# A change to a kernel

A Trainium2 kernel in raw Bass. Each change is traced through the code before it is run; then its result is given, and at the end why.

## The inputs

From the reference program:

~~~python
D_MODEL = 1024
BATCH = 1
SEQ = 1024
DEPTH = 1
DEC_BATCH = 1
DEC_SEQ = 64
PAST_LEN = 512
CHUNK = 64
HEAD_DIM = 64
A_HEADS = 8
A_KV = 2
IDX_HEADS = 4
IDX_DIM = 64
TOPK_MAX = 256
Q_BLOCK = 128
B_HEADS = 8
B_KV = 2
WINDOW = 128
W_CHUNKS = WINDOW // CHUNK
A_WIDTH = A_HEADS * HEAD_DIM
B_WIDTH = B_HEADS * HEAD_DIM
N_BUCKETS = 32
MAX_DISTANCE = 1024
EPS = 1e-6
NEG = -1e30
COL_NAMES = ('a_q', 'a_k', 'a_v', 'a_z', 'i_q', 'i_k', 'i_w', 'b_q', 'b_k', 'b_v', 'b_z', 'g_a', 'g_b')
COL_SIZES = (A_WIDTH, A_KV * HEAD_DIM, A_KV * HEAD_DIM, A_WIDTH, IDX_HEADS * IDX_DIM, IDX_DIM, IDX_HEADS,
             B_WIDTH, B_KV * HEAD_DIM, B_KV * HEAD_DIM, B_WIDTH, D_MODEL, D_MODEL)
IN_WIDTH = sum(COL_SIZES)
kernel_name = 'hybrid_dsa_swa_stream_step'
_drawn_inputs = setup_inputs
def setup_inputs(seed: int = 0) -> dict:
    key = jax.random.key(seed)
    ks = jax.random.split(key, 22)
    f32 = jnp.float32
    def nrm(k, shape, s=1.0):
        return s * jax.random.normal(k, shape, f32)
    wc = min(WINDOW, PAST_LEN)
    return {
        'x_prompt': nrm(ks[0], (BATCH, SEQ, D_MODEL)),
        'x_sample': nrm(ks[1], (DEC_BATCH, DEC_SEQ, D_MODEL)),
        'cache_a_k': nrm(ks[2], (DEPTH, DEC_BATCH, PAST_LEN, A_KV, HEAD_DIM)),
        'cache_a_v': nrm(ks[3], (DEPTH, DEC_BATCH, PAST_LEN, A_KV, HEAD_DIM)),
        'cache_a_ik': nrm(ks[4], (DEPTH, DEC_BATCH, PAST_LEN, IDX_DIM)),
        'cache_b_k': nrm(ks[5], (DEPTH, DEC_BATCH, wc, B_KV, HEAD_DIM)),
        'cache_b_v': nrm(ks[6], (DEPTH, DEC_BATCH, wc, B_KV, HEAD_DIM)),
        'c_prompt': nrm(ks[7], (BATCH, D_MODEL)),
        'c_sample': nrm(ks[8], (DEC_BATCH, D_MODEL)),
        'norm_g': 1.0 + nrm(ks[9], (DEPTH, D_MODEL), 0.05),
        'w_ada': nrm(ks[10], (DEPTH, D_MODEL, 3 * D_MODEL), 0.5 * D_MODEL ** -0.5),
        'b_ada': nrm(ks[11], (DEPTH, 3 * D_MODEL), 0.01),
        'w_in': nrm(ks[12], (DEPTH, D_MODEL, IN_WIDTH), D_MODEL ** -0.5),
        'a_q_norm': 1.0 + nrm(ks[13], (DEPTH, HEAD_DIM), 0.05),
        'a_k_norm': 1.0 + nrm(ks[14], (DEPTH, HEAD_DIM), 0.05),
        'b_q_norm': 1.0 + nrm(ks[15], (DEPTH, HEAD_DIM), 0.05),
        'b_k_norm': 1.0 + nrm(ks[16], (DEPTH, HEAD_DIM), 0.05),
        'b_sinks': nrm(ks[17], (DEPTH, B_HEADS)),
        'rel_bias': nrm(ks[18], (N_BUCKETS, A_HEADS + B_HEADS), 0.5),
        'w_oa': nrm(ks[19], (DEPTH, A_WIDTH, D_MODEL), A_WIDTH ** -0.5),
        'w_ob': nrm(ks[20], (DEPTH, B_WIDTH, D_MODEL), B_WIDTH ** -0.5),
        'w_out': nrm(ks[21], (DEPTH, D_MODEL, D_MODEL), D_MODEL ** -0.5),
    }
def setup_inputs(seed=0):
    import zlib
    import numpy as np
    out = dict(_drawn_inputs(seed))
    spreads = {}
    factors = {'cache_a_k': 5.068,
     'cache_a_v': 3.998,
     'cache_a_ik': 4.492,
     'b_ada': 4.099,
     'a_q_norm': 8.0,
     'b_q_norm': 43.38,
     'b_sinks': 64.0,
     'rel_bias': 6.302}
    for name, (base, spread) in spreads.items():
        noise = np.random.default_rng([zlib.crc32(name.encode()), seed]).standard_normal(out[name].shape)
        drawn = base * np.exp(spread * noise) if base else spread * noise
        out[name] = jnp.asarray(drawn.astype(out[name].dtype))
    for name, factor in factors.items():
        out[name] = (out[name] * factor).astype(out[name].dtype)
    return out
~~~

## The kernel

This version passes the check below. Parts that the changes do not touch are left out, as marked.

~~~python
import concourse.bass as bass
from concourse import mybir
from contextlib import ExitStack
F32 = mybir.dt.float32
F32R = mybir.dt.float32r
BF16 = mybir.dt.bfloat16
I32 = mybir.dt.int32
ALU = mybir.AluOpType
ACT = mybir.ActivationFunctionType
AX = mybir.AxisListType
D = 1024
KD = D // 128
SEQ, DEC, PAST, WIN = 1024, 64, 512, 128
TOK = SEQ + DEC
NT = SEQ // 128 + 1
SAMPLE = NT - 1
HD = 64
# ... lines 18 to 21 left out
GROUPS = [(0, 384), (384, 384), (768, 320)]
# ... lines 23 to 25 left out
BIAS_L = 1151
# ... lines 27 to 34 left out
def build_program(nc, t):
    ctx = ExitStack()
    with ctx:
        def at(name, shape, dt, offset):
            return nc.alloc_sbuf_tensor_at(name, shape, dt, offset=SBUF0 + offset)
        def sem(name):
            return ctx.enter_context(nc.semaphore(name))
        PS = ctx.enter_context(nc.psum_tensor("PS", [128, 8, 512], F32))
# ... lines 43 to 46 left out
        WB = 69632
# ... lines 48 to 50 left out
        XB = WB + 65536 + 8192
        XT = at("XT", [128, KD, TOK], F32, XB)
        IQT = at("IQT", [128, 4, TOK], F32R, XB)
        IKT = at("IKT", [128, 2, SEQ], F32R, XB + 17408)
        IKTS = at("IKTS", [128, 2, PAST + DEC], F32R, XB + 25600)
        STG2 = at("STG2", [128, 2, CW], F32, XB + 30208)
        STG = at("STG", [128, 3, CW], F32, XB)
# ... lines 58 to 60 left out
        SCB = XB + 34816
        SC = at("SC", [128, 4800], F32, SCB)
        SM = SCB + 19200
# ... lines 64 to 75 left out
        off = [SM]
# ... lines 77 to 84 left out
        IDF = small("IDF", [128, 128])
# ... lines 86 to 120 left out
        BTA = at("BTA", [128, 8, 1024], F32, 0)
        BTB = at("BTB", [128, 8, 256], F32, 32768)
        KTA = at("KTA", [128, 2, 2, SEQ], F32R, 40960)
        KTAS = at("KTAS", [128, 2, 2, PAST + DEC], F32R, 57344)
        QKV = at("QKV", [128, 2, NAT_W], F32, WB)
        QS = at("QS", [128, 16, 2, HD], F32R, WB + 12288)
        KS = at("KS", [128, 4, 4, HD], F32R, WB + 20480)
        QT = [at("QT0", [128, 16, 128], F32R, WB + 24576), at("QT1", [128, 16, 128], F32R, WB + 65536)]
        QTP = at("QTP", [128, 16, DEC], F32R, WB + 24576)
        BTAP = at("BTAP", [128, 4, PAST + DEC], F32, 23552)
        BTBP = at("BTBP", [128, 4, WIN + DEC], F32, 121856)
        IDP = at("IDP", [DEC, 2, DEC], BF16, 66560)
# ... lines 133 to 135 left out
        VA0 = at("VA0", [128, 128], F32, SCB + 18432)
        KTB = at("KTB", [128, 2, 2, SEQ], F32R, 102400)
        KTBS = at("KTBS", [128, 2, 2, WIN + DEC], F32R, 118784)
        VA = at("VA", [128, 8, 128], F32, 121856)
        VAS = at("VAS", [128, 5, 128], F32, 125952)
        VB = at("VB", [128, 8, 128], F32, 128512)
# ... lines 142 to 150 stand in the diff
        KSC = at("KSC", [128, 2, 4, HD], F32R, SCB + 16384)
        ATS = at("ATS", [128, 2, 4, 128], F32, off[0])
        CK = at("CK", [128, 5, 128], F32, off[0] + 8192)
        ZH = at("ZH", [128, KD, TOK], F32R, 0)
# ... lines 155 to 157 left out
        ZST = [at(f"ZST{g}", [128, KD, GROUPS[g][1]], F32, (WB, WB + 12288, 122880)[g]) for g in range(3)]
        WOH = [at("WOH0", [128, KD, 128], F32R, 135168), at("WOH1", [128, KD, 128], F32R, XB)]
        WOL = [at("WOL0", [128, KD, 128], F32R, 139264), at("WOL1", [128, KD, 128], F32R, XB + 4096)]
        ORAW = at("ORAW", [128, 2, KD, 128], F32, XB + 8192)
        GT = at("GT", [128, 3, 2, 384], F32, XB + 16384)
# ... lines 163 to 178 left out
        attd = nc.dram_tensor("attd", [D, TOK], F32).ap()
        btad = nc.dram_tensor("btad", [128, 8, 1024], F32).ap()
        btbd = nc.dram_tensor("btbd", [128, 8, 256], F32).ap()
# ... lines 182 to 235 left out
        stg2_out = [sem(f"stg2_out{i}") for i in range(2)]
        stg_out = [sem(f"stg_out{i}") for i in range(3)]
        kva_in = sem("kva_in")
        kvb_in = sem("kvb_in")
# ... lines 240 to 246 stand in the diff
        xg_ready = sem("xg_ready")
        xn4_ready = sem("xn4_ready")
        qs_hi = sem("qs_hi")
        qs_lo = sem("qs_lo")
        k_out = sem("k_out")
# ... lines 252 to 255 left out
        min_done = sem("min_done")
        exp_done = sem("exp_done")
        tr_pe = sem("tr_pe")
        tev_dve = sem("tev_dve")
        tev_act = sem("tev_act")
        pv_pe = sem("pv_pe")
# ... lines 262 to 266 left out
        zr_done = sem("zr_done")
        att_done = sem("att_done")
        att_out = [sem(f"att_out{i}") for i in range(2)]
        z_in = [sem(f"z_in{i}") for i in range(3)]
# ... lines 271 to 273 left out
        oraw_in = [sem(f"oraw_in{i}") for i in range(2)]
# ... lines 275 to 300 left out
        PARTS = [(0, 128), (128, 512), (512, TOK)]
        SQ_ACT = (1, 3, 4, 5, 6, 7)
        HORDER = [(f, part) for f in range(2) for part in range(3)]
# ... lines 304 to 323 left out
        STG_Q = [p - NT for p in range(NP)]
# ... lines 325 to 336 left out
        UNITS = [(tt, br, h) for tt in range(NT) for br in range(2) for h in (SPAIRS if tt == SAMPLE else HEADS)]
        NU = len(UNITS)
        U8 = 16 * SAMPLE
        GEND = [max(u for u, x in enumerate(UNITS) if x[:2] == (g // 2, g % 2)) + 1 for g in range(2 * NT)]
        AZ = [(0, 0), (1, 0), (0, 1), (1, 1), (2, 0), (2, 1)]
        def nh(tt):
            return 4 if tt == SAMPLE else 8
        OPROJ = [(0, 0), (0, 1), (1, 0), (1, 1), (0, 2), (1, 2)] + [(j, g) for j in range(2, KD) for g in range(3)]
# ... lines 345 to 356 stand in the diff
                TP[base + 9 + j].append(("Q", tt, j))
            for j in range(2):
                TP[base + 13 + j].append(("K", tt, j))
        for i in range(5):
            TP[16 * (2 + i) + 6].append(("C", i, 0))
        for g in range(2 * NT):
            TP[GEND[g] + 2].append(("R", g, 0))
        TQ = [(s, x) for s in range(S0, S1) for x in TP[s]]
        TIDX = {x: q for q, (_, x) in enumerate(TQ)}
        EARLY_T = 4
        assert all(TQ[n][1] == ("Q", 0, n) for n in range(EARLY_T))
# ... lines 368 to 375 stand in the diff
        def k_stores(tt):
            return tt + 1 + (tt >= SAMPLE - 1) + (tt >= SAMPLE)
        EV = []
        for q, (_, x) in enumerate(TQ):
            if x[0] == "P" and unit_keys(x[1]) > 512:
                EV.append("SV"[x[2]])
            else:
                EV.append("V" if EV.count("V") <= EV.count("S") else "S")
        def evacs(q):
            return EV[:q + 1].count("V"), EV[:q + 1].count("S")
        def wait_evacs(eng, q):
            v, a = evacs(q)
            if v:
                eng.wait_ge(tev_dve, v)
            if a:
                eng.wait_ge(tev_act, a)
# ... lines 392 to 398 stand in the diff
            src = bank(4 + q % 2).rearrange("p (b n) -> p b n", b=4)
            if x[0] == "P":
# ... lines 401 to 413 stand in the diff
                if x[1] >= 2:
                    eng.wait_ge(qk_pe, 16 * (x[1] - 1))
                r = rows_of(x[1])
                last = copy(QTP[:, 4 * x[2]:4 * x[2] + 4, :] if x[1] == SAMPLE else QT[x[1] % 2][:, 4 * x[2]:4 * x[2] + 4, :], src[:, :, 0:r])
            elif x[0] == "R":
                g, n = x[1], nh(x[1] // 2)
                if g >= 2:
                    eng.wait_ge(rdd_out[g % 2], 16 * (g // 2))
                last = copy(RDT[0:n, g % 2, :], src[0:n, 0, :])
            else:
                if x[0] == "C":
                    dst = KTAS[:, :, :, 128 * x[1]:128 * (x[1] + 1)] if x[1] < 4 else KTBS[:, :, :, 0:WIN]
                elif x[1] == SAMPLE:
                    dst = KTBS[:, :, :, WIN:WIN + DEC] if x[2] else KTAS[:, :, :, PAST:PAST + DEC]
                else:
                    dst = (KTB if x[2] else KTA)[:, :, :, tcols(x[1])]
# ... lines 430 to 455 left out
        def _(sp):
# ... lines 457 to 479 left out
            def xn_load(tt):
                src = t["x_sample"] if tt == SAMPLE else t["x_prompt"][tcols(tt), :]
                sp.dma_start(XNAT[tt][0:rows_of(tt), :], src).then_inc(x_in[tt], 16)
# ... lines 483 to 485 left out
            for dst, src in ((IDF[:], t["ident"]), (NG[:], t["ng_cols"]), (BADA[:], t["bada_cols"])):
                sp.dma_start(dst, src).then_inc(consts_in, 16)
            for tt in range(4, NT):
                xn_load(tt)
            for k in range(KD):
                wada_load(0, k)
                if k == 2:
                    for dst, src in ((RELB[:], t["rel_bias"]), (ONEH[:], t["onehot"]), (GAM[:], t["gammas"]), (SINK[:], t["sinks"])):
                        sp.dma_start(dst, src).then_inc(late_in, 16)
# ... lines 495 to 507 left out
            for i in range(ITEMS):
                if i < NT:
                    r = rows_of(i)
                    sp.wait_ge(idx_evac, i + 1)
                    dst = t["sa_ik"] if i == SAMPLE else t["pa_ik"][tcols(i), :]
                    sp.dma_start(dst, NIDX[0:r, i % 2, 256:320]).then_inc(ik_out[i % 2], 16)
# ... lines 514 to 522 left out
            for p, (c, j, w) in enumerate(PIECES):
# ... lines 524 to 535 left out
                else:
                    b = 4 * (c - 4) + w[1]
                    g0, gn = GROUPS[w[2]]
                    sp.dma_start(gz[128 * b:128 * (b + 1), g0:g0 + gn], STG[:, q % 3, 0:gn]).then_inc(stg_out[q % 3], 16)
# ... lines 540 to 549 left out
                if c == NCH - 1 and j == 0:
# ... lines 551 to 557 left out
                    for dst, src in ((t["pa_v"], snat[0:SEQ, 640:768]), (t["sa_v"], snat[SEQ:TOK, 640:768]),
# ... lines 559 to 562 left out
                        sp.dma_start(dst, src).then_inc(copy_out, 16)
                if c == NCH - 1 and j == 9:
                    sp.wait_ge(bias_out, 16 * 5)
                    sp.wait_ge(lo_done, KD * NCH)
                    sp.dma_start(BT0[:], btad[:, :, 896:1024]).then_inc(kva_in, 16)
                    sp.wait_ge(mask_done, NT)
                    sp.dma_start(VA0[:], snat[0:128, 640:768]).then_inc(kva_in, 16)
                if c == NCH - 1 and j == 8:
                    sp.wait_ge(xn4_ready, 1)
                    sp.dma_start(t["pa_k"][tcols(0), :], XNB[:, 8:10, :]).then_inc(k_out, 16)
            sp.wait_ge(piece_pe, NP)
            vp = snat[0:SEQ, :].rearrange("(n p) c -> p n c", p=128)
            sp.dma_start(BTB[:], btbd).then_inc(kvb_in, 16)
            sp.dma_start(VB[:], vp[:, :, 1408:1536]).then_inc(kvb_in, 16)
            sp.dma_start(BTA[:, :, 768:1024], btad[:, :, 768:1024]).then_inc(kvc_in, 16)
            sp.dma_start(VA[:], vp[:, :, 640:768]).then_inc(kvc_in, 16)
            for dst, src in ((CK[:, 0:4, :], t["cache_ak"].rearrange("(n p) c -> p n c", p=128)), (CK[:, 4, :], t["cache_bk"]),
                             (VAS[:, 0:4, :], t["cache_av"].rearrange("(n p) c -> p n c", p=128)),
                             (VAS[0:DEC, 4, :], snat[SEQ:TOK, 640:768]),
                             (VBS[:, 0, :], t["cache_bv"]), (VBS[0:DEC, 1, :], snat[SEQ:TOK, 1408:1536])):
                sp.dma_start(dst, src).then_inc(rest_in, 16)
            for i in range(3):
                sp.wait_ge(stg_out[i], 16 * NST[i])
            wo_v = t["w_o"].rearrange("(k p) n -> p k n", p=128)
            att_v = attd.rearrange("(k p) n -> p k n", p=128)
            wout_v = t["w_out"].rearrange("(k p) n -> p k n", p=128)
            def o_load(j):
                if j >= KD:
                    return
# ... lines 592 to 641 stand in the diff
                    sp.dma_start(ATS[:, g % 2, :, 0:r],
                                 gz[512 * (g % 2):512 * (g % 2) + 512, tcols(g // 2)].rearrange("(b p) n -> p b n", p=128)).then_inc(zt_in[g % 2], 16)
                if s in RB_AT:
                    g = RB_AT[s]
                    n = nh(g // 2)
                    wait_evac(sp, TIDX[("R", g, 0)])
                    sp.dma_start(rdd[g, 0:n, :], RDT[0:n, g % 2, :]).then_inc(rdd_out[g % 2], 16)
                if s - 1 in RB_AT:
                    g = RB_AT[s - 1]
                    r = rows_of(g // 2)
                    sp.wait_ge(rdd_out[g % 2], 16 * (g // 2 + 1))
# ... lines 653 to 659 stand in the diff
                    r = rows_of(tt)
                    if tt >= 1:
                        sp.wait_ge(xn4_ready, tt + 1)
                        dst = t["sa_k"] if tt == SAMPLE else t["pa_k"][tcols(tt), :]
                        sp.dma_start(dst, XNB[0:r, 8:10, :]).then_inc(k_out, 16)
                    if tt == SAMPLE:
                        sp.dma_start(t["sb_k"][WIN - DEC:WIN, :], XNB[0:r, 18:20, :]).then_inc(k_out, 16)
                    if tt == SAMPLE - 1:
                        sp.dma_start(t["pb_k"], XNB[0:r, 18:20, :]).then_inc(k_out, 16)
                if s in OUT_AT:
                    g = OUT_AT[s]
                    tt, br = g // 2, g % 2
# ... lines 672 to 678 stand in the diff
                    sp.wait_ge(m_dve, i - 2)
                if i >= 1:
                    g_load(i)
                if i == 6:
# ... lines 683 to 685 left out
                if g == 2:
                    o_load(j + 2)
# ... lines 688 to 697 left out
            def x_load(i):
# ... lines 699 to 703 left out
                src = t["x_sample"] if tt == SAMPLE else t["x_prompt"][tcols(tt), :]
                sp.dma_start(XR[0:rows_of(tt), i % 3, :], src[:, YW * c:YW * (c + 1)]).then_inc(xr_in[i % 3], 16)
# ... lines 706 to 709 left out
            for i in range(NYC * NT):
# ... lines 711 to 715 left out
                dst = t["y_sample"] if tt == SAMPLE else t["y_prompt"][tcols(tt), :]
                sp.dma_start(dst[:, YW * c:YW * (c + 1)], YO[0:rows_of(tt), i % 3, :]).then_inc(y_out[i % 3], 16)
# ... lines 718 to 722 left out
            sp.wait_ge(k_out, 16 * k_stores(SAMPLE))
# ... lines 724 to 728 left out
        def _(pool):
# ... lines 730 to 761 left out
            for p, (c, j, w) in enumerate(PIECES):
                if c == 1:
                    continue
                if w[0] == "z":
                    z = ZP.index(p)
                    q = STG_Q[p]
                    gn = GROUPS[w[2]][1]
                    pool.wait_ge(piece_ev, p + 1)
                    pool.wait_ge(stg_out[q % 3], 16 * (q // 3))
                    nc.gpsimd.tensor_tensor(STG[:, q % 3, 0:gn], ZS[:, z % 2, 0:gn], ZC[:, z % 2, 0:gn], ALU.mult).then_inc(z_pool, 1)
# ... lines 772 to 774 left out
            def wo_low(j):
                pool.wait_ge(ow_hi, j + 1)
                nc.gpsimd.tensor_tensor(WOL[j % 2][:], ORAW[:, j % 2, :, :], WOH[j % 2][:].bitcast(F32), ALU.subtract).then_inc(ow_lo, 1)
            pool.wait_ge(wgate_pe, GK)
            pool.wait_ge(rms_ready, 1)
            for s in range(S0, S1):
                tt = prep(s, NORM_AT)
                if tt is not None:
# ... lines 783 to 789 left out
                    last.then_inc(xg_ready, 1)
                    pool.wait_ge(xg_ready, tt + 1)
                    if tt >= 1:
                        pool.wait_ge(k_out, 16 * k_stores(tt - 1))
                        pool.wait_ge(qs_lo, tt)
                    nc.gpsimd.tensor_tensor(XNB[0:r, :, :], XG[0:r, :, :],
                                            RYQ[0:r, 20 * tt:20 * tt + 20].unsqueeze(2).broadcast_to([r, 20, HD]), ALU.mult).then_inc(xn4_ready, 1)
                tt = prep(s, SPLIT_AT)
                if tt is not None:
                    r = rows_of(tt)
                    if tt >= 1:
                        pool.wait_ge(tr_pe, TIDX[("K", tt - 1, 1)] + 1)
# ... lines 802 to 810 left out
                    for br in range(2):
                        nc.gpsimd.tensor_tensor(QS[0:r, 8 * br:8 * br + 8, 1, :], XNB[0:r, 10 * br:10 * br + 8, :],
                                                QS[0:r, 8 * br:8 * br + 8, 0, :].bitcast(F32), ALU.subtract)
                    for b in range(2):
                        for br in range(2):
                            last = nc.gpsimd.tensor_tensor(KS[0:r, 2 * br:2 * br + 2, 2 + b, :], XNB[0:r, 10 * br + 8:10 * br + 10, :],
                                                           KS[0:r, 2 * br:2 * br + 2, 0, :].bitcast(F32), ALU.subtract)
                    last.then_inc(qs_lo, 1)
                if s == NU - 1:
                    wo_low(0)
                if s in ZR_AT:
                    g = ZR_AT[s]
                    r = rows_of(g // 2)
# ... lines 824 to 830 stand in the diff
                    for b in range(2):
                        last = nc.gpsimd.tensor_tensor(KSC[:, :, 2 + b, :], CK[:, i, :].rearrange("p (h d) -> p h d", h=2),
                                                       KSC[:, :, 0, :].bitcast(F32), ALU.subtract)
                    last.then_inc(cache_lo, 1)
            wo_low(1)
            for i in range(3 * KD):
                j, g = OPROJ[i]
                g0, gn = GROUPS[g]
                pool.wait_ge(m_hi, i + 1)
                nc.gpsimd.tensor_tensor(ML[:, j, g0:g0 + gn], TM[:, i % 2, 2, 0:gn], MH[:, j, g0:g0 + gn].bitcast(F32), ALU.subtract).then_inc(m_lo, 1)
                if g == 2 and j + 2 < KD:
                    pool.wait_ge(ow_hi, j + 3)
                    nc.gpsimd.tensor_tensor(WOL[j % 2][:], ORAW[:, j % 2, :, :], WOH[j % 2][:].bitcast(F32), ALU.subtract).then_inc(ow_lo, 1)
# ... lines 844 to 859 left out
        def _(act):
# ... lines 861 to 882 left out
            for q in range(2 * NT):
                tt, half = q // 2, q % 2
# ... lines 885 to 917 left out
            def relus(tt):
                for h in range(4):
                    n = SHEADS.index((tt, h))
                    r, nk = rows_of(tt), keys_of(tt)
# ... lines 922 to 924 left out
            def nat_evac(c, j, p):
                r = rows_of(j)
                dst = STG2[0:r, p % 2, :] if c == 1 else STG[0:r, STG_Q[p] % 3, :]
                if c == 1 and p >= 2:
                    act.wait_ge(stg2_out[p % 2], 16 * (p // 2))
                nc.scalar.activation(dst, bank(pbank(p))[0:r, :], ACT.Copy).then_inc(nat_copied, 1)
# ... lines 931 to 938 left out
            for i in range(ITEMS + 1):
# ... lines 940 to 952 left out
                if i >= 1:
# ... lines 954 to 960 left out
                    if j < SAMPLE:
                        dst = IKT[:, :, tcols(j)]
                    elif j == SAMPLE:
                        dst = IKTS[:, :, PAST:PAST + DEC]
                    else:
                        dst = IKTS[:, :, 128 * (j - NT):128 * (j - NT + 1)]
                    nc.scalar.activation(dst, bank(3)[:, 0:256].rearrange("p (h n) -> p h n", h=2)[:, :, 0:r], ACT.Copy).then_inc(idx_tev, 1)
# ... lines 968 to 970 left out
            def bias_table(j):
                if j < 4:
                    cols, dst, first = slice(256 * j, 256 * j + 256), btad, 127 + 256 * j
                else:
                    cols, dst, first = slice(0, 256), btbd, 8 * BIAS_L + 895
# ... lines 976 to 978 left out
            for p, (c, j, w) in enumerate(PIECES):
# ... lines 980 to 987 left out
                else:
                    gn = GROUPS[w[2]][1]
                    if w[0] == "g":
                        nc.scalar.activation(STG[:, q % 3, 0:gn], bank(pbank(p))[:, 0:gn], ACT.Sigmoid).then_inc(piece_ev, 1)
                    else:
# ... lines 993 to 996 left out
                        nc.scalar.activation(ZC[:, z % 2, 0:gn], bank(pbank(p))[:, 0:gn], ACT.Copy).then_inc(piece_ev, 1)
# ... lines 998 to 1004 left out
                if c == NCH - 1 and j == 9:
                    t_evac(act, nc.scalar.copy, TQ[1][1], tev_act)
            def attention_high(q):
                g, half = AZ[q]
                g0, gn = GROUPS[g]
# ... lines 1010 to 1016 stand in the diff
                if s == 32:
                    act.wait_ge(rest_in, 96)
                if s == NU:
                    act.wait_ge(sink_sum, NT)
                    nc.scalar.activation(ES[:, 0, 0:4], SD[:, 0:4], ACT.Exp).then_inc(sink_act, 1)
                for x in TP[s]:
                    if EV[TIDX[x]] == "S" and TIDX[x] != 1:
                        t_evac(act, nc.scalar.copy, x, tev_act)
                if 0 <= s < NU:
                    u = s
# ... lines 1027 to 1035 stand in the diff
                    attention_high(0)
                if s == U8 + 4:
                    attention_high(1)
                if s == U8 + 5:
                    act.wait_ge(oraw_in[0], 16)
                    act.wait_ge(qk_pe, U8)
                    nc.scalar.activation(WOH[0][:], ORAW[:, 0, :, :], ACT.Copy).then_inc(ow_hi, 1)
                if s in SINK_AT and s < NU:
                    tt = SINK_AT[s]
                    act.wait_ge(sink_sum, tt + 1)
                    nc.scalar.activation(ES[:, 0, :], SD[:], ACT.Exp).then_inc(sink_act, 1)
                if s == NU + 1:
                    act.wait_ge(min_done, NU)
                    attention_high(2)
                if s in CACHE_STEP:
                    i = CACHE_STEP[s]
                    if i >= 1:
                        act.wait_ge(tr_pe, TIDX[("C", i - 1, 0)] + 1)
# ... lines 1054 to 1056 left out
            act.wait_ge(pv_pe, NU // 2)
            attention_high(3)
            act.wait_ge(oraw_in[1], 16)
            nc.scalar.activation(WOH[1][:], ORAW[:, 1, :, :], ACT.Copy).then_inc(ow_hi, 1)
            for i in range(3 * KD):
                j, g = OPROJ[i]
                g0, gn = GROUPS[g]
                act.wait_ge(m_dve, i + 1)
                nc.scalar.activation(MH[:, j, g0:g0 + gn], TM[:, i % 2, 2, 0:gn], ACT.Copy).then_inc(m_hi, 1)
# ... lines 1066 to 1068 left out
                if g == 2 and j + 2 < KD:
                    act.wait_ge(oraw_in[j % 2], 16 * (j // 2 + 2))
                    act.wait_ge(o_pe, i + 1)
                    nc.scalar.activation(WOH[j % 2][:], ORAW[:, j % 2, :, :], ACT.Copy).then_inc(ow_hi, 1)
# ... lines 1073 to 1081 left out
        def _(dve):
# ... lines 1083 to 1092 left out
            V.tensor_tensor(CSIL[:, :, 0:2], CS[:], CG[:], ALU.mult).then_inc(c_ready, 1)
            dve.wait_ge(ss_set, 1)
            for a, b in ((0, 4), (4, NT)):
# ... lines 1096 to 1104 left out
                for tt in range(a, b):
                    r = rows_of(tt)
                    V.tensor_scalar(XNAT[tt][0:r, :], XNAT[tt][0:r, :], RY[0:r, tt:tt + 1], None, ALU.mult).then_inc(xn_ready, 1)
# ... lines 1108 to 1110 left out
            V.tensor_copy(IDB[:], IDF[:]).then_inc(ident_ready, 1)
# ... lines 1112 to 1132 left out
            def h_low(q, n):
                f, part = HORDER[q]
# ... lines 1135 to 1159 left out
            def scores(tt):
                r, nk = rows_of(tt), keys_of(tt)
# ... lines 1162 to 1193 left out
            def mask(tt):
                r, nk = rows_of(tt), keys_of(tt)
                V.tensor_scalar(MASK[0:r, MOFF[tt]:MOFF[tt] + nk], SC[0:r, SOFF[tt]:SOFF[tt] + nk],
                                -2.0e38, NEG_BIG, ALU.is_gt, ALU.mult).then_inc(mask_done, 1)
# ... lines 1198 to 1206 left out
            for tt in range(2):
                nk = keys_of(tt)
                link(V.memset(MASK[:, MOFF[tt]:MOFF[tt] + nk], 0.0))
                V.memset(MASK[0:CHUNK, MOFF[tt] + nk - CHUNK:MOFF[tt] + nk], NEG_BIG).then_inc(mask_done, 1)
# ... lines 1211 to 1218 left out
            V.tensor_scalar(ry, ry, -HD ** -0.5, None, ALU.mult).then_inc(rms_ready, 1)
            pick_rounds((SAMPLE,), KSEL_S // 8, 3)
            def attention_low(q):
                g, half = AZ[q]
                ks = slice(4 * half, 4 * half + 4)
                g0, gn = GROUPS[g]
                dve.wait_ge(az_hi, q + 1)
                V.tensor_tensor(ZL[:, ks, g0:g0 + gn], ZST[g][:, ks, :], ZH[:, ks, g0:g0 + gn].bitcast(F32), ALU.subtract).then_inc(az_lo, 1)
            for s in range(S0, S1):
# ... lines 1228 to 1233 left out
                if s == 6:
                    dve.wait_ge(kvb_in, 32)
                    for i in range(2):
                        V.tensor_copy(IDP[:, i, :], IDF[0:DEC, 0:DEC])
                        half = slice(DEC * i, DEC * (i + 1))
                        V.tensor_copy(SINKP[half, :], SINK[half, :].rearrange("p (a b) -> p a b", b=2)[:, :, i])
                        V.tensor_scalar(NSINKP[half, :], SINK[half, :].rearrange("p (a b) -> p a b", b=2)[:, :, i], -1.0, None, ALU.mult)
                    V.memset(BTB[0:CHUNK, :, 192:256], NEG_BIG)
                    link(V.memset(BTB[CHUNK:128, :, 0:64], NEG_BIG))
                if s == 16:
                    dve.wait_ge(kvc_in, 32)
# ... lines 1245 to 1251 stand in the diff
                    r, nk = 128, unit_keys(u)
                    if br == 0:
                        j0 = 896 - 128 * tt
                        bias = BTAP[:, h, :] if tt == SAMPLE else BTA[:, h, j0:j0 + nk] if tt else BT0[:, h, :]
                        init = 3.0e38
                    else:
                        j0 = 128 if tt == 0 else 0
# ... lines 1259 to 1268 stand in the diff
                    n = nh(tt)
                    dve.wait_ge(min_done, GEND[2 * tt + 1])
                    if tt >= 1:
                        dve.wait_ge(sink_act, tt)
                    V.tensor_tensor(SD[:, 0:n], NM[:, 1, 0:n], (SINKP if tt == SAMPLE else SINK)[:], ALU.add).then_inc(sink_sum, 1)
                for x in TP[s]:
                    if EV[TIDX[x]] == "V":
                        t_evac(dve, V.tensor_copy, x, tev_dve)
                if s in RD_AT:
                    g = RD_AT[s]
                    tt, br = g // 2, g % 2
                    n = nh(tt)
                    dve.wait_ge(exp_done, GEND[g])
# ... lines 1282 to 1284 left out
                    if g >= 2:
                        dve.wait_ge(tr_pe, TIDX[("R", g - 2, 0)] + 1)
                    V.reciprocal(RDEN[:, br, 0:n], DEN[:, br, 0:n]).then_inc(rden_done, 1)
                if s in FIN_AT:
                    g = FIN_AT[s]
                    r = rows_of(g // 2)
                    dve.wait_ge(pv_pe, GEND[g] // 2)
                    dve.wait_ge(zt_in[g % 2], 16 * (g // 2 + 1))
                    z = ATS[:, g % 2, :, 0:r]
                    V.tensor_tensor(z, bank(6 + g % 2)[:, 0:4 * r].rearrange("p (b n) -> p b n", b=4), z, ALU.mult).then_inc(att_done, 1)
                if s == U8 + 2:
                    dve.wait_ge(qk_pe, U8 - 8)
# ... lines 1297 to 1306 stand in the diff
                gn = GROUPS[g][1]
                dve.wait_ge(o_pe, i + 1)
                dve.wait_ge(g_in[i % 3], 32 * (i // 3 + 1))
                if i >= 2:
                    dve.wait_ge(m_lo, i - 1)
                V.tensor_tensor(TM[:, i % 2, 0, 0:gn], bank(2 * (i % 2))[:, 0:gn], GT[:, (i + 2) % 3, 0, 0:gn], ALU.mult)
                link(V.tensor_tensor(TM[:, i % 2, 1, 0:gn], bank(2 * (i % 2) + 1)[:, 0:gn], GT[:, (i + 2) % 3, 1, 0:gn], ALU.mult))
                V.tensor_tensor(TM[:, i % 2, 2, 0:gn], TM[:, i % 2, 0, 0:gn], TM[:, i % 2, 1, 0:gn], ALU.add).then_inc(m_dve, 1)
# ... lines 1315 to 1318 left out
            for i in range(NYC * NT):
# ... lines 1320 to 1324 left out
                V.tensor_tensor(YT[0:r, i % 3, :], bank(4 + i % 3)[0:r, 0:YW],
                                GATE[0:r, int(tt == SAMPLE), YW * c:YW * (c + 1)], ALU.mult).then_inc(y_mul, 1)
        @block.tensor
        def _(pe):
            T = nc.tensor
# ... lines 1330 to 1345 left out
            def project(i, f):
                r = rows_of(i)
                part = [q for q in range(3) if PARTS[q][1] >= 128 * i + r][0]
                pe.wait_ge(lo_done, 4 * (f + 1))
                pe.wait_ge(hl_done, 12 * f + 4 * part + 4)
# ... lines 1351 to 1366 left out
            def bias_rows(i):
                n = min(512, BIAS_L - 512 * i)
                T.matmul(bank((4, 5, 7)[i])[0:16, 0:n], RELB[:], ONEH[:, 512 * i:512 * i + n], start=True, stop=True).then_inc(bias_pe, 1)
# ... lines 1370 to 1401 left out
            def score_head(tt, h):
                r, nk = rows_of(tt), keys_of(tt)
# ... lines 1404 to 1413 left out
            def piece(p, quarters=range(4)):
# ... lines 1415 to 1427 left out
                for k in range(2 * quarters[0], 2 * quarters[-1] + 2):
# ... lines 1429 to 1431 left out
                    else:
                        g0, gn = GROUPS[w[2]]
# ... lines 1434 to 1447 left out
            for i in range(ITEMS + 1):
# ... lines 1449 to 1455 left out
                if i >= 1:
# ... lines 1457 to 1462 left out
                    for h in range(6):
                        if h < 4 and j >= NT:
                            continue
                        dst = bank(2)[:, 128 * h:128 * h + r] if h < 4 else bank(3)[:, 128 * (h - 4):128 * (h - 4) + r]
# ... lines 1467 to 1476 left out
            def transposes(x):
                q = TIDX[x]
                if q >= 2:
                    wait_evac(pe, q - 2)
                out = bank(4 + q % 2)
                if x[0] == "P":
# ... lines 1483 to 1492 stand in the diff
                    last = T.transpose(out[0:n, 0:128], RDEN[:, g % 2, 0:n], IDF[:])
                else:
                    if x[0] == "C":
                        r = 128
                        pe.wait_ge(cache_lo, x[1] + 1)
                        src = [KSC[:, kv, 2 * p:2 * p + 2, :] for kv in range(2) for p in range(2)]
                    else:
                        r = rows_of(x[1])
                        pe.wait_ge(qs_lo, x[1] + 1)
                        if x[0] == "Q":
                            src = [QS[0:r, 4 * x[2] + b, :, :] for b in range(4)]
                        else:
                            src = [KS[0:r, 2 * x[2] + kv, 2 * p:2 * p + 2, :] for kv in range(2) for p in range(2)]
                    for b in range(4):
                        last = T.transpose(out[:, 128 * b:128 * b + r].bitcast(F32R), src[b].rearrange("p a d -> p (a d)"), IDR[0:r, 0:r])
                last.then_inc(tr_pe, 1)
# ... lines 1509 to 1516 left out
            for s in range(S0, S1):
# ... lines 1518 to 1525 left out
                if 0 <= s < NU:
                    u = s
                    tt, br, h = UNITS[u]
                    nk = unit_keys(u)
                    if h == 0:
                        wait_evacs(pe, TIDX[("K", tt, 1)])
                    if u >= 2:
                        pe.wait_ge(min_done, u - 1)
# ... lines 1534 to 1539 left out
                    kv = h // 2 if tt == SAMPLE else h // 4
                    for b in range(0, nk, 512):
                        m = min(512, nk - b)
                        out = PS[:, 2 * (u % 2) + b // 512, 0:m]
                        for part in range(2):
                            last = T.matmul(out, q, keys[:, kv, part, k0 + b:k0 + b + m],
                                            start=(part == 0), stop=(part == 1 and br == 1))
                        if br == 0:
                            r = rows_of(tt)
                            last = T.matmul(out, ident, MASK[0:r, MOFF[tt] + b:MOFF[tt] + b + m], start=False, stop=True)
                    last.then_inc(qk_pe, 1)
# ... lines 1551 to 1558 stand in the diff
                    g = 2 * tt + br
                    if h == 0 and g >= 2:
                        pe.wait_ge(att_done, g - 1)
                    kb = (nk + 127) // 128
                    for b in range(kb):
                        m = min(128, nk - 128 * b)
                        for kv in range(2):
                            half = slice(HD * kv, HD * (kv + 1))
                            if br == 0:
# ... lines 1568 to 1574 stand in the diff
                j, g = OPROJ[i]
                g0, gn = GROUPS[g]
                if g == 0:
                    pe.wait_ge(ow_lo, j + 1)
                if i < 2:
                    pe.wait_ge(min_done, NU)
# ... lines 1581 to 1652 left out
~~~

## The check

Each version is built for the chip and then run in the instruction-level simulator with its race detector on. The run must end, and the outputs must be finite and agree with the reference within bounds. A version can fail by a data race, a semaphore race, a deadlock, NaN or inf, wrong values, a read of memory that it has not written, or a refusal by the build. The simulator fills memory that was never written with NaN and refuses most reads of bytes that still belong to an earlier tile. The race detector takes semaphore waits and drains, with what follows from them, as order. Queue order serves between TensorE's matmuls and transposes, except in the row-tile case below; on another engine it does not order a compute instruction's write after an earlier compute instruction's read, whatever the distance. It also counts as data races, when nothing orders them, two engines on one PSUM bank and 32-partition quadrant, reads included; two matmuls from different row tiles of one tiling mode into one bank and quadrant; and two Pool instructions in which different Q7 cores both read or both write the same 16 partitions, the cores being counted from each operand's start partition. A wait on an engine's compute instruction covers its earlier compute instructions. Most reads of SBUF or PSUM bytes last written under another tensor's name are refused, padding included.

## Change 1, to the kernel above

~~~diff
--- before.py
+++ after.py
@@ -142,9 +142,10 @@
         VBS = at("VBS", [128, 2, 128], F32, 132608)
         XNB = at("XNB", [128, 20, HD], F32, XB + 8192)
         XG = at("XG", [128, 20, HD], F32, XB + 13312)
-        LG = [at("LG0", [128, 1024], F32, XB), at("LG1", [128, 1024], F32, XB + 4096)]
-        PB = [at("PB0", [128, 1024], F32, SCB), at("PB1", [128, 1024], F32, SCB + 4096), at("PB2", [128, 1024], F32, off[0] + 4096)]
+        PB = [at(f"PB{i}", [128, 1024], F32, o) for i, o in enumerate((XB, XB + 4096, SCB, SCB + 4096, off[0] + 4096))]
+        NPB = len(PB)
         RB = at("RB", [128, 4, 128], F32, 67584)
+        RBX = at("RBX", [128, 4, 128], F32, XB + 16384)
         RDT = at("RDT", [8, 2, 128], F32, 133632)
         PT = [at("PT0", [128, 1024], F32, SCB + 8192), at("PT1", [128, 1024], F32, SCB + 12288),
               at("PT2", [128, 1024], F32, XB + 18432)]
@@ -240,7 +241,7 @@
         kvc_in = sem("kvc_in")
         rest_in = sem("rest_in")
         bta_in = sem("bta_in")
-        btp_in = sem("btp_in")
+        btp_in = [sem(f"btp_in{i}") for i in range(2)]
         zt_in = [sem(f"zt_in{i}") for i in range(2)]
         qkv_in = [sem(f"qkv_in{i}") for i in range(2)]
         rms_ready = sem("rms_ready")
@@ -345,12 +346,23 @@
         def unit_keys(u):
             tt, br, _ = UNITS[u]
             return keys_b(tt) if br else keys_of(tt)
+        def paired(u):
+            return unit_keys(u) <= 256
+        PSLOT = []
+        for u in range(NU):
+            PSLOT.append(PSLOT[-1] if paired(u) and u % 2 else len(set(PSLOT)))
+        def p_col(u, b):
+            return 128 * (b + (u % 2) * ((unit_keys(u) + 127) // 128) * paired(u))
+        def slot_free(u):
+            return (max([v for v in range(u) if PSLOT[v] == PSLOT[u] - 3]) // 2 + 1) if PSLOT[u] >= 3 else 0
         S0, S1 = -23, NU + 9
         TP = {s: [] for s in range(S0, S1)}
         for s in range(S0, S1):
-            if 0 <= s - 2 < NU:
-                for j in range((unit_keys(s - 2) + 511) // 512):
-                    TP[s].append(("P", s - 2, j))
+            if 0 <= s - 3 < NU and not paired(s - 3):
+                for j in range((unit_keys(s - 3) + 511) // 512):
+                    TP[s].append(("P", s - 3, j))
+            if 0 <= s - 4 < NU and paired(s - 4) and s % 2 == 0:
+                TP[s].append(("P", s - 4, 0))
         for tt in range(NT):
             base = 16 * (tt - 1)
             for j in range(4):
@@ -368,8 +380,9 @@
         PREP0 = {16 * (tt - 1): tt for tt in range(NT)}
         CACHE_STEP = {16 * (2 + i): i for i in range(5)}
         LOAD_AT, NORM_AT, SPLIT_AT = -7, -5, 2
-        RD_AT, RB_AT, FIN_AT = ({GEND[g] + d: g for g in range(2 * NT)} for d in (1, 3, 4))
-        ZR_AT, OUT_AT = ({GEND[g] + (d if g < 2 * NT - 1 else e): g for g in range(2 * NT)} for d, e in ((7, 5), (8, 6)))
+        RD_AT, RB_AT, FIN_AT = ({GEND[g] + d: g for g in range(2 * NT)} for d in (1, 3, 5))
+        ZR_AT, OUT_AT = ({GEND[g] + (d if g < 2 * NT - 1 else e): g for g in range(2 * NT)} for d, e in ((8, 6), (9, 7)))
+        ZT_AT = {GEND[g] + 1 + (g == 2 * NT - 1): g for g in range(2 * NT)}
         SINK_AT = {GEND[2 * tt + 1]: tt for tt in range(NT)}
         def prep(s, after):
             return PREP0.get(s - after)
@@ -392,7 +405,7 @@
         def wait_evac(eng, q):
             eng.wait_ge(tev_dve if EV[q] == "V" else tev_act, evacs(q)[EV[q] == "S"])
         def last_t(u):
-            return TIDX[("P", u, (unit_keys(u) + 511) // 512 - 1)]
+            return TIDX[("P", u - u % 2 * paired(u), (unit_keys(u) + 511) // 512 - 1)]
         def t_evac(eng, copy, x, done):
             q = TIDX[x]
             eng.wait_ge(tr_pe, q + 1)
@@ -401,13 +414,21 @@
                 u, j = x[1], x[2]
                 r, nk = 128, unit_keys(u) - 512 * j
                 full, part = min(4, nk // 128), nk % 128 if nk < 512 else 0
-                dst = PT[u % 3][:, 512 * j:512 * (j + 1)].rearrange("p (b n) -> p b n", b=4)
-                if u >= 3:
-                    eng.wait_ge(pv_pe, (u - 3) // 2 + 1)
-                if full:
-                    last = copy(dst[:, 0:full, 0:r], src[:, 0:full, 0:r])
-                if part:
-                    last = copy(dst[0:part, full, 0:r], src[0:part, full, 0:r])
+                dst = PT[PSLOT[u] % 3][:, 512 * j:512 * (j + 1)].rearrange("p (b n) -> p b n", b=4)
+                if slot_free(u):
+                    eng.wait_ge(pv_pe, slot_free(u))
+                if paired(u):
+                    nb = full + (part > 0)
+                    src = src[:, 0:2 * nb, :].rearrange("p (u b) n -> p u b n", u=2)
+                    dst = dst[:, 0:2 * nb, :].rearrange("p (u b) n -> p u b n", u=2)
+                    last = copy(dst[:, :, 0:full, 0:r], src[:, :, 0:full, 0:r])
+                    if part:
+                        last = copy(dst[0:part, :, full, 0:r], src[0:part, :, full, 0:r])
+                else:
+                    if full:
+                        last = copy(dst[:, 0:full, 0:r], src[:, 0:full, 0:r])
+                    if part:
+                        last = copy(dst[0:part, full, 0:r], src[0:part, full, 0:r])
             elif x[0] == "Q":
                 if x[1] == 1:
                     eng.wait_ge(min_done, 8)
@@ -592,50 +613,21 @@
                 if j >= 2:
                     sp.wait_ge(ow_lo, j - 1)
                 sp.dma_start(ORAW[:, j % 2, :, :], wo_v[:, :, 128 * j:128 * (j + 1)]).then_inc(oraw_in[j % 2], 16)
-            def z_load(g):
-                for i in range(2):
-                    sp.wait_ge(att_out[i], 16 * min(3 * (g + 1), NT))
-                g0, gn = GROUPS[g]
-                sp.dma_start(ZST[g][:], att_v[:, :, g0:g0 + gn]).then_inc(z_in[g], 16)
             def g_load(i):
                 j, g = OPROJ[i]
                 g0, gn = GROUPS[g]
                 for b in range(2):
                     sp.dma_start(GT[:, (i + 2) % 3, b, 0:gn], gz[D * (1 + b) + 128 * j:D * (1 + b) + 128 * (j + 1), g0:g0 + gn]).then_inc(g_in[i % 3], 16)
-            def early_loads():
-                sp.wait_ge(qs_lo, NT)
-                sp.wait_ge(tr_pe, TIDX[("K", SAMPLE, 1)] + 1)
-                sp.wait_ge(k_out, 16 * k_stores(SAMPLE))
-                sp.wait_ge(xn4_ready, NT)
-                z_load(1)
-                for j in range(2):
-                    o_load(j)
             for s in range(S0, S1):
-                if s == U8 - 8:
-                    sp.wait_ge(min_done, U8 - 8)
-                    for i in range(2):
-                        sp.dma_start(BTAP[DEC * i:DEC * (i + 1), :, :], btad.rearrange("p (a b) j -> p a b j", b=2)[0:DEC, :, i, 384:384 + PAST + DEC]
-                                     ).then_inc(btp_in, 16)
-                    sp.wait_ge(xg_ready, NT)
-                    z_load(0)
-                if s == U8 - 4:
-                    sp.wait_ge(pv_pe, (U8 - 8) // 2)
-                    for i in range(2):
-                        sp.dma_start(BTBP[DEC * i:DEC * (i + 1), :, :], btbd.rearrange("p (a b) j -> p a b j", b=2)[0:DEC, :, i, 0:WIN + DEC]
-                                     ).then_inc(btp_in, 16)
-                if s == U8:
-                    early_loads()
                 if s == NU + 1:
                     sp.wait_ge(exp_done, NU)
                     g_load(0)
-                if s == 13:
-                    sp.dma_start(BTA[:, :, 0:768], btad[:, :, 0:768]).then_inc(bta_in, 16)
                 tt = prep(s, LOAD_AT)
                 if tt is not None and tt >= 2:
                     sp.wait_ge(xg_ready, tt - 1)
                     sp.dma_start(QKV[0:rows_of(tt), tt % 2, :], snat[tcols(tt), :]).then_inc(qkv_in[tt % 2], 16)
-                if s in RD_AT:
-                    g = RD_AT[s]
+                if s in ZT_AT:
+                    g = ZT_AT[s]
                     r = rows_of(g // 2)
                     if g >= 2:
                         sp.wait_ge(att_out[g % 2], 16 * (g // 2))
@@ -653,7 +645,8 @@
                     if g >= 1:
                         sp.wait_ge(zr_done, g)
                     for kv in range(2):
-                        sp.dma_start(RB[HD * kv:HD * (kv + 1), :, 0:r],
+                        dst = RBX if g // 2 == SAMPLE else RB
+                        sp.dma_start(dst[HD * kv:HD * (kv + 1), :, 0:r],
                                      bass.AP(rdd.tensor, 1024 * g + 4 * r * kv, [[0, HD], [r, 4], [1, r]])).then_inc(rb_in, 16)
                 tt = prep(s, SPLIT_AT)
                 if tt is not None:
@@ -672,7 +665,10 @@
                     sp.wait_ge(zr_done, g + 1)
                     sp.dma_start(attd[512 * br:512 * (br + 1), tcols(tt)].rearrange("(b p) n -> p b n", p=128),
                                  ATS[:, g % 2, :, 0:rows_of(tt)]).then_inc(att_out[g % 2], 16)
-            z_load(2)
+            for i in range(2):
+                sp.wait_ge(att_out[i], 16 * NT)
+            g0, gn = GROUPS[2]
+            sp.dma_start(ZST[2][:], att_v[:, :, g0:g0 + gn]).then_inc(z_in[2], 16)
             for i in range(3 * KD):
                 j, g = OPROJ[i]
                 if i >= 3:
@@ -824,7 +820,7 @@
                     pool.wait_ge(att_done, g + 1)
                     pool.wait_ge(rb_in, 32 * (g + 1))
                     z = ATS[:, g % 2, :, 0:r]
-                    nc.gpsimd.tensor_tensor(z, z, RB[:, :, 0:r], ALU.mult).then_inc(zr_done, 1)
+                    nc.gpsimd.tensor_tensor(z, z, (RBX if g // 2 == SAMPLE else RB)[:, :, 0:r], ALU.mult).then_inc(zr_done, 1)
                 if s in CACHE_STEP:
                     i = CACHE_STEP[s]
                     pool.wait_ge(cache_hi, i + 1)
@@ -1010,7 +1006,35 @@
                 act.wait_ge(z_in[g], 16)
                 ks = slice(4 * half, 4 * half + 4)
                 nc.scalar.activation(ZH[:, ks, g0:g0 + gn], ZST[g][:, ks, :], ACT.Copy).then_inc(az_hi, 1)
+            def z_load(g):
+                for i in range(2):
+                    act.wait_ge(att_out[i], 16 * 3 * (g + 1))
+                g0, gn = GROUPS[g]
+                nc.scalar.dma_start(ZST[g][:], attd.rearrange("(k p) n -> p k n", p=128)[:, :, g0:g0 + gn]).then_inc(z_in[g], 16)
             for s in range(S0, S1):
+                if s == 13:
+                    nc.scalar.dma_start(BTA[:, :, 0:768], btad[:, :, 0:768]).then_inc(bta_in, 16)
+                if s == U8 - 6:
+                    act.wait_ge(min_done, U8 - 8)
+                    for i in range(2):
+                        nc.scalar.dma_start(BTAP[DEC * i:DEC * (i + 1), :, :], btad.rearrange("p (a b) j -> p a b j", b=2)[0:DEC, :, i, 384:384 + PAST + DEC]
+                                            ).then_inc(btp_in[0], 16)
+                if s == U8 - 3:
+                    act.wait_ge(pv_pe, (U8 - 8) // 2)
+                    for i in range(2):
+                        nc.scalar.dma_start(BTBP[DEC * i:DEC * (i + 1), :, :], btbd.rearrange("p (a b) j -> p a b j", b=2)[0:DEC, :, i, 0:WIN + DEC]
+                                            ).then_inc(btp_in[1], 16)
+                if s == U8 - 2:
+                    act.wait_ge(xg_ready, NT)
+                    z_load(0)
+                if s == U8 + 1:
+                    act.wait_ge(qs_lo, NT)
+                    act.wait_ge(tr_pe, TIDX[("K", SAMPLE, 1)] + 1)
+                    act.wait_ge(xn4_ready, NT)
+                    act.wait_ge(k_out, 16 * k_stores(SAMPLE))
+                    z_load(1)
+                    for j in range(2):
+                        nc.scalar.dma_start(ORAW[:, j, :, :], t["w_o"].rearrange("(k p) n -> p k n", p=128)[:, :, 128 * j:128 * (j + 1)]).then_inc(oraw_in[j], 16)
                 if s == 0:
                     nc.scalar.activation(ES[:, 1, :], IDF[:, 0:8], ACT.Exp)
                     act.wait_ge(mask_done, NT)
@@ -1027,9 +1051,7 @@
                     tt, br, h = UNITS[u]
                     r, nk = 128, unit_keys(u)
                     act.wait_ge(min_done, u + 1)
-                    if u >= 3:
-                        act.wait_ge(tr_pe, last_t(u - 3) + 1)
-                    nc.scalar.activation(PB[u % 3][0:r, 0:nk], LG[u % 2][0:r, 0:nk], ACT.Exp, scale=-1.0,
+                    nc.scalar.activation(PB[u % NPB][0:r, 0:nk], PB[u % NPB][0:r, 0:nk], ACT.Exp, scale=-1.0,
                                          bias=NM[0:r, br, h:h + 1], accum_out=DEN[0:r, br, h:h + 1]).then_inc(exp_done, 1)
                 if s == U8:
                     act.wait_ge(min_done, U8 - 8)
@@ -1245,7 +1267,9 @@
                 if s == 32:
                     dve.wait_ge(bta_in, 16)
                 if s == U8:
-                    dve.wait_ge(btp_in, 64)
+                    dve.wait_ge(btp_in[0], 32)
+                if s == GEND[2 * SAMPLE]:
+                    dve.wait_ge(btp_in[1], 32)
                 if 0 <= s < NU:
                     u = s
                     tt, br, h = UNITS[u]
@@ -1259,10 +1283,10 @@
                         bias = BTBP[:, h, :] if tt == SAMPLE else BTB[:, h, j0:j0 + nk]
                         init = (NSINKP if tt == SAMPLE else NSINK)[:, h:h + 1]
                     dve.wait_ge(qk_pe, u + 1)
-                    if u >= 2:
-                        dve.wait_ge(exp_done, u - 1)
+                    if u >= NPB:
+                        dve.wait_ge(tr_pe, last_t(u - NPB) + 1)
                     v = PS[0:r, 2 * (u % 2):2 * (u % 2) + 2, :].rearrange("p b n -> p (b n)")[:, 0:nk]
-                    V.tensor_tensor_reduce(out=LG[u % 2][0:r, 0:nk], in0=v, in1=bias, scale=1.0, scalar=init,
+                    V.tensor_tensor_reduce(out=PB[u % NPB][0:r, 0:nk], in0=v, in1=bias, scale=1.0, scalar=init,
                                            op0=ALU.add, op1=ALU.min, accum_out=NM[0:r, br, h:h + 1]).then_inc(min_done, 1)
                 if s in SINK_AT:
                     tt = SINK_AT[s]
@@ -1297,10 +1321,10 @@
                     attention_low(0)
                 if s == U8 + 6:
                     attention_low(1)
-                if s == NU + 2:
+                if s == NU + 3:
                     dve.wait_ge(qk_pe, NU)
                     attention_low(2)
-            dve.wait_ge(zr_done, 2 * NT)
+            dve.wait_ge(zr_done, 2 * SAMPLE)
             attention_low(3)
             for i in range(3 * KD):
                 j, g = OPROJ[i]
@@ -1483,10 +1507,11 @@
                     u = x[1]
                     tt = UNITS[u][0]
                     r, nk = 128, unit_keys(u)
-                    pe.wait_ge(exp_done, u + 1)
-                    for b in range(4 * x[2], min(4 * x[2] + 4, (nk + 127) // 128)):
-                        m = min(128, nk - 128 * b)
-                        last = T.transpose(out[0:m, 128 * (b % 4):128 * (b % 4) + r], PB[u % 3][0:r, 128 * b:128 * b + m], IDF[0:r, 0:r])
+                    pe.wait_ge(exp_done, u + 1 + paired(u))
+                    for v in (u, u + 1)[0:1 + paired(u)]:
+                        for b in range(4 * x[2], min(4 * x[2] + 4, (nk + 127) // 128)):
+                            m, c = min(128, nk - 128 * b), p_col(v, b) % 512
+                            last = T.transpose(out[0:m, c:c + r], PB[v % NPB][0:r, 128 * b:128 * b + m], IDF[0:r, 0:r])
                 elif x[0] == "R":
                     g, n = x[1], nh(x[1] // 2)
                     pe.wait_ge(rden_done, g + 1)
@@ -1551,8 +1576,8 @@
                 for x in TP[s]:
                     if TIDX[x] >= EARLY_T:
                         transposes(x)
-                if 0 <= s - 3 < NU and s % 2 == 0:
-                    u = s - 4
+                if 0 <= s - 4 < NU and s % 2 == 1:
+                    u = s - 5
                     tt, br, h = UNITS[u]
                     r, nk = 128, unit_keys(u)
                     wait_evacs(pe, last_t(u + 1))
@@ -1568,7 +1593,7 @@
                                 v = VAS[0:m, b, half] if tt == SAMPLE else VA[0:m, b, half] if tt else VA0[:, half]
                             else:
                                 v = VBS[0:m, b, half] if tt == SAMPLE else VB[0:m, max(tt - 1, 0) + b, half]
-                            last = T.matmul(PS[half, 6 + br, 128 * h:128 * h + r], v, PT[(u + kv) % 3][0:m, 128 * b:128 * b + r],
+                            last = T.matmul(PS[half, 6 + br, 128 * h:128 * h + r], v, PT[PSLOT[u + kv] % 3][0:m, p_col(u + kv, b):p_col(u + kv, b) + r],
                                             start=(b == 0), stop=(b == kb - 1))
                     last.then_inc(pv_pe, 1)
             for i in range(3 * KD):
~~~

### Trace

1. The hunks, in order.
- `LG` is removed. `PB` becomes five buffers (XB, XB+4096, SCB, SCB+4096, off[0]+4096). `RBX` is new at XB+16384.
- `btp_in` becomes two semaphores.
- `paired`, `PSLOT`, `p_col` and `slot_free` are new. "P" entries move to s=u+3, or u+4 for a pair.
- `FIN_AT`, `ZR_AT` and `OUT_AT` move one step later. `ZT_AT` is new.
- `last_t` and `t_evac` handle pairs and wait on `pv_pe` by slot.
- SP loses the `BTA`, `BTAP`, `BTBP`, `ZST0/1` and first two `ORAW` loads. It uses `ZT_AT` and `RBX`, and inlines the `ZST[2]` load.
- Pool reads `RBX` for the sample tile.
- ACT issues the moved loads. Exp runs in place and drops its `tr_pe` wait.
- DVE splits the `btp_in` wait, writes `PB[u % 5]` behind `tr_pe`, runs `attention_low(2)` at NU+3 and waits for `zr_done` 16.
- PE transposes pairs; the PV matmuls move to odd s with u=s-5.

2. Constants. NT=9 and U8=128. `SPAIRS` is left out; `nh` gives four units per sample branch, so NU=136, GEND[g]=8(g+1) up to 128, then 132 and 136. S1=145 holds the latest entry, `OUT_AT` 143.

3. `PB` ring. Can DVE overwrite `PB[u % 5]` before it is read?
- `dve.wait_ge(tr_pe, last_t(u - NPB) + 1)` waits for the transposes of u-5. Those waited `exp_done, u + 1 + paired(u)`, so the Exp is covered too.
- u=5 and u=6 both need ("P",0,0), issued at s=4. u=40 needs unit 35 at s=38. u=135 needs unit 130 at s=133. All are issued before step u.
- The Exp waits `min_done, u + 1`, and its input and output cover identical elements.

4. First writes of `PB`. `PB2` lies over `SC`, which DVE's `mask` reads, and queue order does not cover that.
- DVE waits `qk_pe` 3. PE issued unit 2 after `min_done` 1, and that increment covers DVE's earlier instructions.
- Are the masks earlier? ACT waits `mask_done, NT` at s=0 and SP waits for it before loading `VA0` onto `kva_in`. The calls to `mask` and the `kva_in` wait are left out.
- `PB0/1` take the bytes of `LG0/1`, with the same first writer. The earlier tenant of off[0]+4096 is left out. ACT's earlier work reaches DVE through `wait_evacs(pe, TIDX[("K", tt, 1)])` and `qk_pe`.
- `WOH1` at XB is written after `pv_pe, NU // 2`, and `WOL1` after `ow_hi` 2.

5. Dropped waits, `NM` and `DEN`.
- Step 3 gives `exp_done` ≥ u-4.
- The `SD` read of `NM[:, 1]` at s=128 precedes the write at u=132. `qk_pe` 133 follows `min_done` 131, which covers it.
- The reciprocal of `DEN` for g=15 is at s=129, and the Exp of u=132 waits `min_done` 133.

6. Pair layout.
- nk=128: nb=1, and the odd unit sits at column 128. `src[:, 0:2]` splits as u=2, b=1.
- nk=256: the odd unit sits at columns 256 and 384, filling 512 columns, one bank.
- nk=192 (sample, second branch): full=1, part=64, nb=2. Blocks 1 and 3 hold 64 partitions, and the copy reads only `[0:part]`.
- PV reads `PT[...][0:m, p_col(u + kv, b)...]`, the same columns. Unpaired units keep `128 * b`.
- Groups have even size, so both units of a pair agree on `paired`.

7. `PT` slots. `slot_free` waits for the PV of the last unit in slot PSLOT-3.
- Slot 3 (u=6, copied at s=10) needs `pv_pe` 1, issued at s=5.
- An odd unpaired u is copied at u+3 and needs at the latest the pair starting at u-3, whose PV is at u+2.
- The first pair after unpaired units, u=40 at s=44, needs unit 37, `pv_pe` 19, issued at s=41.
- PV at step s waits for the copy `last_t(u + 1)` from step s-1. Every wait points to an earlier step.
- Banks 4 and 5 still alternate behind `wait_evac(pe, q - 2)`. TQ[0..3] stay the Q items with engines V, S, V, S.

8. Loads moved to ACT, a HWDGE queue; source and destination are both F32, so no cast.
- `BTA` at s=13: ACT holds `min_done` 13. DVE waited `kvb_in, 32` at s=6, and those DMAs were issued after SP's waits on `bias_out` and `piece_pe, NP`. Source and destination are both ordered.
- `BTAP` (23552 to 32768, inside `BTA`) waits `min_done` 120, the last first-branch prompt unit.
- `BTBP` (121856 to 124928, inside `VA`) waits `pv_pe` 60. That PV is at s=123 and the wait is at s=125.
- Each `btp_in` is waited at its full 32, at s=128 and s=132, before the first reads.
- `ZST0` over `QKV` keeps `xg_ready, NT`. `ZST1` and `ORAW` keep all four waits of `early_loads`.
- The `att_out` waits at 48 and 96 are unambiguous, because each later store follows SP's wait on the previous value in the `ZT_AT` block. The Trainium skill, "DMA: Bandwidth & Descriptors", warns that two DMAs in flight on one semaphore can fill each other's count; that wait keeps one in flight.
- Later `o_load` increments follow `ow_lo`, and so the first loads.

9. `RBX` spans XB+16384 to XB+18432.
- It overlaps the tail of `XG` (13312+5120). Pool's last read of `XG` is in its `SPLIT_AT` block at s=114, before its `zr_done` 16, for which SP waits before the g=16 load.
- `ORAW` ends at XB+16384 and `PT2` starts at XB+18432.
- `g_load(0)` writes `GT` slot 2 from XB+22528. `g_load(1)` writes slot 0 over `RBX`, but after `att_out` 144 on both semaphores, so after `zr_done` 18.
- The g=17 load waits `zr_done` 17, and Pool reads behind `rb_in`.

10. `zr_done, 2 * SAMPLE`. The address of `ZL` is left out. In the printed lines `RB` is last read at g=15, the 16th increment, so the lowered wait still covers every read of `RB`. `qk_pe, NU` has already been waited at s=139.

11. Tail schedule, tested for a cycle.
- SP at s=133 needs `att_out[0]` 128, stored at s=129 after Pool's s=128.
- SP at s=136 needs `zr_done` 16 from Pool's s=136. That needs `att_done` 16 (DVE s=133), `rb_in` 512 (SP s=132) and `wo_low(0)`, which needs `ow_hi` from ACT's s=133.
- SP at s=137 waits `exp_done` 136, which depends on nothing later on SP, then stores g=15. The g=17 load at s=138 waits for that store; at s=137 it would precede it.
- FIN for g=17 at s=141 needs `pv_pe` 68 (s=139). `ZR` follows at 142 and the store at 143.
- DVE at s=139 needs `az_hi` 3 from ACT's s=137.

12. Weighing. No printed line leaves a conflict unordered, and no wait cycle was found. The riskiest new access is DVE's write into the shared ring, closed by `dve.wait_ge(tr_pe, last_t(u - NPB) + 1)`. The ACT-issued `BTA` load comes next, closed through `min_done` and `kvb_in`. The remaining risk is a race against a tenant in the omitted lines. The version is expected to pass.

Verdict before the run: it passes the check (chance of passing: 80 in 100).

### Result

The version passed the check. It also gave the right result on a Trainium2 chip.

## Why change 1 passed

A near version deadlocked:

~~~text
DeadlockException: Deadlock detected!
simulate(): machine quiescent with 37 timeline(s) still parked — deadlock:
  core 0 I-10916: parked on SemWait { wait: SyncWait { sync_type: semaphore, id: 229, ant_name: Some("az_lo"), wait_mode: sem_ge_imm, wait_value: Some(4), wait_reg: None }, receive_overhead_ns: 29 }
  core 0 I-1673: parked on SemWait { wait: SyncWait { sync_type: semaphore, id: 220, ant_name: Some("att_done"), wait_mode: sem_ge_imm, wait_value: Some(18), wait_reg: None }, receive_overhead_ns: 8 }
[cut]
~~~

From that version to this one:

~~~diff
--- before.py
+++ after.py
@@ -383,4 +383,5 @@
         RD_AT, RB_AT, FIN_AT = ({GEND[g] + d: g for g in range(2 * NT)} for d in (1, 3, 5))
         ZR_AT, OUT_AT = ({GEND[g] + (d if g < 2 * NT - 1 else e): g for g in range(2 * NT)} for d, e in ((8, 6), (9, 7)))
+        ZT_AT = {GEND[g] + 1 + (g == 2 * NT - 1): g for g in range(2 * NT)}
         SINK_AT = {GEND[2 * tt + 1]: tt for tt in range(NT)}
         def prep(s, after):
@@ -626,6 +627,6 @@
                     sp.wait_ge(xg_ready, tt - 1)
                     sp.dma_start(QKV[0:rows_of(tt), tt % 2, :], snat[tcols(tt), :]).then_inc(qkv_in[tt % 2], 16)
-                if s in RD_AT:
-                    g = RD_AT[s]
+                if s in ZT_AT:
+                    g = ZT_AT[s]
                     r = rows_of(g // 2)
                     if g >= 2:
~~~

The tightest place is the SP queue at the tail. The load of `ATS` for group g first waits `sp.wait_ge(att_out[g % 2], 16 * (g // 2))`, which SP's own store of group g-2 must meet. Within one step the load block stands before the `OUT_AT` block, so that store must belong to an earlier step. This rule comes from the code.

For g=17 the wait is `att_out[1]` 128, the eighth store, that of g=15. The change moves that store from s=136 to 128+9=137. The near version loaded at `RD_AT`, 136+1=137, so SP parked ahead of the store it needed. In the kernel before the change, the store at s=136 kept the order.

`ZT_AT = {GEND[g] + 1 + (g == 2 * NT - 1): ...}` moves the load to s=138. The next closest case, g=16, loads at 133 against a store at 129.

The printed part of the message shows only downstream waiters. Without the load, DVE stops at `zt_in[1]` 144, so `att_done` never reaches 18, likely Pool's `att_done, g + 1` wait. `attention_low(3)` comes later on DVE, so `az_lo` never reaches 4; that waiter's line is left out.

The trace in hindsight. Step 11 decided it: "The g=17 load at s=138 waits for that store; at s=137 it would precede it" is the near version's deadlock. Step 12 named the `PB` ring and the `BTA` load as riskiest and did not list this line.

Steps resting on left-out lines: step 2 inferred NU=136 without `SPAIRS`; steps 3, 6 and 7 assumed key counts from `keys_of` and `keys_b`; step 5's "about u-12" depends on the order of `HEADS` and `SPAIRS`; steps 4 and 10 lacked the `mask` calls, the tenant of off[0]+4096 and the address of `ZL`. The pass with the race detector on settles the doubt about unseen tenants, and the printed wait for `att_done` 18 fits 18 groups.

To carry over. When a step-indexed schedule shifts a store later, recompute for the last, shorter groups the step of every wait on that store's semaphore on the same queue. Where the two steps coincide, check which block comes first in the loop body.
